# A change to a kernel

A Trainium2 kernel in raw Bass. Each change is traced through the code before it is run; then its result is given, and at the end why.

## The inputs

From the reference program:

~~~python
D_MODEL = 1024
BATCH = 1
SEQ = 256
DEPTH = 2
GRID_W = 64
CTX_LEN = 256
HEAD_DIM = 64
N_HEADS_TOTAL = D_MODEL // HEAD_DIM
A_HEADS = N_HEADS_TOTAL // 2
A_KV_HEADS = A_HEADS // 4
A_REP = A_HEADS // A_KV_HEADS
B_HEADS = N_HEADS_TOTAL // 4
C_HEADS = N_HEADS_TOTAL // 4
DIFF_DIM = HEAD_DIM // 2
WIN_H_MAX = 8
WIN_W = 16
Q_BLOCK = 128
FFN_DIM = ((8 * D_MODEL // 3 + 127) // 128) * 128
ROPE_THETA = 10000.0
EPS = 1e-6
IN_SIZES = (A_HEADS * HEAD_DIM, A_KV_HEADS * HEAD_DIM, A_KV_HEADS * HEAD_DIM,
            B_HEADS * HEAD_DIM, B_HEADS * HEAD_DIM, B_HEADS * HEAD_DIM,
            C_HEADS * HEAD_DIM, C_HEADS * HEAD_DIM, C_HEADS * HEAD_DIM)
IN_COLS = A_HEADS * HEAD_DIM + 2 * A_KV_HEADS * HEAD_DIM + 3 * B_HEADS * HEAD_DIM + 3 * C_HEADS * HEAD_DIM
N_META = 16
BLOCK = 128
N_PAD = BLOCK - N_META
FOX_HEADS = 8
FOX_HEAD_DIM = D_MODEL // 16
FOX_WIDTH = FOX_HEADS * FOX_HEAD_DIM
GLA_HEADS = 4
GLA_WIDTH = D_MODEL // 2
GLA_DK = GLA_DV // 2
def setup_inputs(seed=0):
    out = dict(first_inputs(seed))
    for name, value in second_inputs(seed + 1).items():
        if name != "x":
            out[name + "_2"] = value
    return out
def setup_inputs(seed=0):
    import zlib
    import numpy as np
    out = dict(_drawn_inputs(seed))
    spreads = {}
    factors = {'g_norm1': 8.0,
     'gq_a': 8.0,
     'gk_a': 8.0,
     'gq_b': 8.0,
     'gk_b': 8.0,
     'rpb_b': 8.0,
     'gq_c': 8.0,
     'gk_c': 8.0,
     'lambda_q1': 6.446,
     'lambda_k1': 5.477,
     'lambda_q2': 5.983,
     'lambda_k2': 3.208,
     'g_subln': 22.815,
     'g_norm2': 5.505,
     'conv_b': 5.971,
     'g_gla_out_2': 95.966,
     'g_post_ffn1_2': 24.032,
     'g_pre_ffn2_2': 22.549,
     'g_post_ffn2_2': 45.577,
     'w_alpha_up_2': 4.149,
     'b_alpha_2': 8.0,
     'b_f_2': 64.0,
     'g_pre_ffn1_2': 8.0,
     'g_pre_mix_2': 8.0,
     'g_post_mix_2': 26.657}
    for name, (base, spread) in spreads.items():
        noise = np.random.default_rng([zlib.crc32(name.encode()), seed]).standard_normal(out[name].shape)
        drawn = base * np.exp(spread * noise) if base else spread * noise
        out[name] = __import__('jax').numpy.asarray(drawn.astype(out[name].dtype))
    for name, factor in factors.items():
        out[name] = (out[name] * factor).astype(out[name].dtype)
    return out
~~~

## The kernel

This version passes the check below. Parts that the changes do not touch are left out, as marked.

~~~python
import math
from contextlib import ExitStack
import numpy as np
import concourse.bass as bass
from concourse import mybir
F32 = mybir.dt.float32
F32R = mybir.dt.float32r
I32 = mybir.dt.int32
ALU = mybir.AluOpType
ACT = mybir.ActivationFunctionType
AX = mybir.AxisListType
P = 128
D = 1024
KT = D // P
FT = 22
TX = 256
TC = 256
T1 = TX + TC
# ... lines 19 to 22 left out
RING = 4
CH = KT * P
ADA_RING = 8
AHEAD = 3
GROUP = 3
X0 = T1 - TX
X2 = X0 - NMETA
BANK = 512
NADA = 6 * KT
# ... lines 32 to 37 stand in the diff
MIX_DENSE, MIX = 41, 49
FIRST_GV, FIRST_FV, FIRST_FQK, FIRST_GR, FIRST_GATE = 5, 9, 13, 21, 25
Z_AT, DIAG_AT, EDGE_AT, LEV_AT, FOX_AT, GLA_AT, SILU_AT = 4, 6, 9, 10, 16, 18, 31
# ... lines 41 to 54 left out
def mix_order():
    tail = [("fox", 0), ("dense", 33), ("fox", 1), ("dense", 34), ("fox", 2), ("dense", 35), ("fox", 3), ("dense", 36),
            ("gla", 0), ("dense", 37), ("gla", 1), ("dense", 38), ("dense", 39), ("gla", 2), ("dense", 40), ("gla", 3)]
    return [("dense", i) for i in range(33)] + tail
def first_chunk(j):
    return KT * (j % 2) + j // 2
class Step:
    def __init__(self, i, k, unroll):
# ... lines 63 to 69 stand in the diff
    for i in range(peel):
# ... lines 71 to 77 stand in the diff
        yield Step(turns, k, unroll)
class Stage:
    def __init__(self, name, source, n, tiles, n0, g0):
        self.name, self.source, self.n, self.tiles, self.n0, self.g0 = name, source, n, tiles, n0, g0
def plan():
# ... lines 83 to 92 left out
    stages, n0, g0 = {}, 0, 0
    for name, source, n, tiles in spec:
        stages[name] = Stage(name, source, n, tiles, n0, g0)
# ... lines 96 to 98 left out
def groups(st):
# ... lines 100 to 105 left out
def build_program(nc, io):
    stages, n_chunks = plan()
    row, n_rows = vector_rows()
    ctx = ExitStack()
    with ctx:
        top = [0]
        def sb(name, shape, dtype=F32, at=None):
            size = 4 * int(np.prod(shape[1:]))
            size = -(-size // 32) * 32
            if at is None:
                at = top[0]
                top[0] += size
            return nc.alloc_sbuf_tensor_at(name, [P] + list(shape[1:]), dtype, offset=base + at)
        slab_bytes = 212832
# ... lines 120 to 125 stand in the diff
        wh = sb("wh", [P, RING, CH], F32R)
        wl = sb("wl", [P, RING, CH], F32R)
        ident = sb("ident", [P, P])
# ... lines 129 to 136 left out
        silu_c = sb("silu_c", [P, KT, 2])
# ... lines 138 to 140 left out
        arena = top[0]
        actH = sb("actH", [P, FT, T1], F32R)
        actL = sb("actL", [P, FT, T1], F32R)
        ffn_top = top[0]
# ... lines 145 to 147 left out
        top[0] = ffn_top
        nsq0 = sb("nsq0", [P, KT, T2])
        nrstd0 = sb("nrstd0", [P, 3, T2])
        assert top[0] <= first_top
        top[0] = arena
        nh32 = sb("nh32", [P, KT, T1])
        top[0] = ffn_top + 4 * 2 * T1
        nsq = sb("nsq", [P, 2, T1])
# ... lines 156 to 161 stand in the diff
        qk = sb("qk", [P, 13, T1])
        swapH = sb("swapH", [P, T1], F32R)
        swapL = sb("swapL", [P, T1], F32R)
# ... lines 165 to 178 left out
        top[0] = probs_at
# ... lines 180 to 183 left out
        ada_rows = sb("ada_rows", [P, 4 * P])
        silu_first = sb("silu_first", [P, KT, 32])
        assert top[0] <= probs_at + 16 * 2 * T1
# ... lines 187 to 195 stand in the diff
        actL2 = sb("actL2", [P, FT, T2], F32R)
        y2 = sb("y2", [P, KT, T2])
        silu2 = sb("silu2", [P, 2, T2])
# ... lines 199 to 205 left out
        top[0] = keep
# ... lines 207 to 216 left out
        top[0] = arena
# ... lines 218 to 239 left out
        top[0] = fox_at
# ... lines 241 to 246 left out
        top[0] = max(mix_top, norm2_top, shared_top)
        assert top[0] <= slab_bytes, top[0]
        ps = ctx.enter_context(nc.psum_tensor("ps", [P, 8, BANK], F32))
        def sem(name):
            return ctx.enter_context(nc.semaphore(name))
# ... lines 252 to 258 stand in the diff
        h_split = sem("h_split")
        l_split = sem("l_split")
        chunk_used = sem("chunk_used")
# ... lines 262 to 270 left out
        act_chain = sem("act_chain")
        dve_chain = sem("dve_chain")
        consts_set = sem("consts_set")
# ... lines 274 to 280 stand in the diff
        mod_ready = sem("mod_ready")
        sq_ready = sem("sq_ready")
# ... lines 283 to 312 left out
        pair_pv = sem("pair_pv")
# ... lines 314 to 392 left out
        before = None
# ... lines 394 to 446 left out
        PAIR_STEPS = (40, 20)
# ... lines 448 to 471 left out
        def head_tiles(l):
            tq = T1 if l == 0 else TX
# ... lines 474 to 492 left out
        S = stages
# ... lines 494 to 501 left out
        ADA_GROUPS = NADA // 4
        block = ctx.enter_context(nc.Block())
        @block.sync
        def _(sp):
            sp.dma_start(rows_in[:], io["rows"].rearrange("(g p) c -> p g c", p=P)).then_inc(rows_loaded, 16)
            for j in range(ADA_FIRST):
                if j >= ADA_RING:
                    sp.wait_ge(ada_used, j - ADA_RING + 1)
                if j == RAW_AT:
                    for c in range(EARLY):
                        sp.wait_ge(l_split, c + 1)
                        sp.dma_start(raw[:, c, :], io["w_qk"][0, KT + c]).then_inc(raw_loaded[c], 16)
                sp.dma_start(ada_raw[:, j % ADA_RING, :], io["w_ada"][0, first_chunk(j)]).then_inc(ada_loaded[j % ADA_RING], 16)
            for st in stages.values():
# ... lines 516 to 518 left out
                for s in steps(sp, st.n, 12 if down else RING):
                    if st.n0 == 0 and s.j < EARLY:
                        continue
                    slot = (st.n0 + s.k) % RING
                    sp.wait_ge(l_split, st.n0 + s.j + 1)
# ... lines 524 to 530 left out
                    sp.dma_start(raw[:, slot, 0:size], src).then_inc(raw_loaded[slot], 16)
# ... lines 532 to 537 left out
        def _(pool):
            pool.dma_start(ident[:], io["ident"]).then_inc(tables_loaded, 16)
            for half in range(2):
                ks = slice(KT // 2 * half, KT // 2 * (half + 1))
                for dst, name in ((xT[:, ks, X0:T1], "xT"), (xT[:, ks, 0:TC], "ctxT")):
                    pool.dma_start(dst, io[name].rearrange("(k p) t -> p k t", p=P)[:, ks]).then_inc(x_loaded[half], 16)
            for l in range(2):
# ... lines 545 to 549 left out
                def attention_tables():
                    pool.dma_start(band[:], io["band"]).then_inc(attn_tables, 16)
                    for qt in range(2):
                        for r in range(2):
                            first = 3 - (2 * qt + r)
                            pool.dma_start(bias_b[64 * r:64 * r + 64, qt].rearrange("p h (k c) -> p h k c", c=64),
                                           io["rpb"][l, :, :, first:first + 4, :]).then_inc(attn_tables, 16)
                if l == 0:
                    pool.wait_ge(ada_used, ADA_FIRST)
                else:
                    pool.wait_ge(h_ready, 8 * (2 * l + 1))
                pool.dma_start(blocks[:], io["blocks"]).then_inc(head_tables, 16)
                pool.dma_start(rope[:], io["rope"]).then_inc(head_tables, 16)
                if l == 0:
                    for j in range(ADA_FIRST, NADA):
                        if j >= ADA_FIRST + 2:
                            pool.wait_ge(ada_used, j - 1)
                        pool.dma_start(ada_rest[:, j % 2, :], io["w_ada"][0, j]).then_inc(ada_rest_loaded[j % 2], 16)
# ... lines 568 to 574 left out
                for st in pair_steps(l):
                    pool.wait_ge(pair_inv, st.g + 1)
                    for c in range(2):
                        w = probs[:, st.g % 4, c, 0:st.nk]
                        last = pool.tensor_scalar(w, w, hinv[:, st.g % 4, c:c + 1], lam[:, l, 6:7] if st.m else 1.0, ALU.mult,
# ... lines 580 to 588 stand in the diff
                pool.wait_ge(y_ready, y_tiles[f"down1_{l}"] + 8)
                for dst, name in ((mask[:, T2 - P:T2], "causal"), (lmask[:], "lmask"), (wal[32:48], "wal%d" % l)):
                    src = io["w_alpha"][l].rearrange("r (t c) -> r t c", c=P) if name.startswith("wal") else io[name]
                    pool.dma_start(dst, src).then_inc(mix_tables, 16)
        @block.tensor
        def _(pe):
# ... lines 595 to 600 left out
            def first_group(st, high, low, base, src=(hH, hL), lo=0, T=T2, ks=range(KT)):
                tiles = [((st.n0 + c) % RING, (st.g0 + c) % 4) for c in range(GROUP)]
                for c, (slot, bank) in enumerate(tiles):
                    pe.wait_ge(l_split, RING + st.n0 + c + 1)
                    pe.wait_ge(bank_free[bank], (st.g0 + c) // 4 + 1)
                for k in ks:
                    pe.wait_ge(high, base + k + 1)
# ... lines 608 to 611 left out
                    pe.wait_ge(low, base + k + 1)
                    for slot, bank in tiles:
                        last = pe.matmul(ps[:, bank, lo:T], tile_w(slot, k)[0], src[1][:, k, lo:T], start=False, stop=k == KT - 1)
                        if k == KT - 1:
                            last.then_inc(chunk_used, 1)
            def feature_major(st, T, src=(hH, hL), peel=0, after=None, skip=0, mid=None, lo=0):
                for s in steps(pe, st.n, RING, peel=max(peel, skip > 0)):
                    if isinstance(s.j, int) and s.j < skip:
                        continue
                    slot, bank = (st.n0 + s.k) % RING, (st.g0 + s.k) % 4
                    pe.wait_ge(l_split, RING + st.n0 + s.j + 1)
                    pe.wait_ge(bank_free[bank], s.over(st.g0, 4) + 1)
                    for k in range(KT):
                        last = product(ps[:, bank, lo:T], *tile_w(slot, k), src[0][:, k, lo:T], src[1][:, k, lo:T],
                                       k == 0, k == KT - 1)
                        if mid and isinstance(s.j, int) and s.j == skip and k == 5:
                            late_norm(mid)
                    last.then_inc(chunk_used, 1)
                    if after:
                        after(s)
            def token_major(st, tiles, hook):
                for i, (j, w) in enumerate(groups(st)):
                    slot, banks = (st.n0 + j) % RING, [(st.g0 + j + i) % 4 for i in range(w)]
                    pe.wait_ge(l_split, RING + st.n0 + j + w)
                    for b, bank in enumerate(banks):
                        pe.wait_ge(bank_free[bank], (st.g0 + j + b) // 4 + 1)
                    for t, t0 in enumerate(tiles):
# ... lines 639 to 642 left out
                        if t == len(tiles) - 1:
                            last.then_inc(chunk_used, w)
                        hook(i, t)
            def ada_chunk(bank, t, chunk, pad):
                for k in range(KT):
                    j = 32 * (k % 4)
                    last = pe.matmul(ps[j:j + 32, bank, t * P:(t + 1) * P], pad[:, k, :], chunk[:, k * P:(k + 1) * P],
                                     start=k < 4, stop=k >= 4)
                last.then_inc(ada_used, 1)
            def turn_rows(bank, g, rows):
                for t in range(4):
# ... lines 654 to 678 stand in the diff
                    pe.wait_ge(l_split, RING + st.n0 + s.j + 1)
                    if part == 0:
                        pe.wait_ge(bank_free[bank], s.i + (st.g0 + s.k // 3) // 4 + 1)
                    for k in range(DOWN_PARTS[part]):
                        kk = 8 * part + k
                        if s.k < 3 and (kk == 0 or kk >= FT - 2):
                            pe.wait_ge(actL_ready, p0 + (FT - 2 if kk == 0 else kk + 1))
                        last = product(ps[:, bank, lo:T], *tile_w(slot, k), src[0][:, kk, lo:T], src[1][:, kk, lo:T],
                                       kk == 0, kk == FT - 1)
                    last.then_inc(chunk_used, 1)
# ... lines 689 to 698 left out
            def pair_attention(l):
# ... lines 700 to 720 left out
                def values(st):
# ... lines 722 to 735 left out
                    last.then_inc(pair_pv, 1)
                run = pair_steps(l)
                n, tq = len(run), T1 if l == 0 else TX
# ... lines 739 to 757 left out
            pe.sem_inc(chunk_used, RING)
# ... lines 759 to 768 left out
            for l in range(2):
                tq = T1 if l == 0 else TX
# ... lines 771 to 773 left out
                else:
                    pe.wait_ge(silu_c_ready, 1)
                    for j in range(ADA_FIRST):
                        g, slot = j // 4, j % ADA_RING
                        if j % 4 == 0 and g >= 2:
                            pe.wait_ge(ada_row_ready, g - 1)
                        pe.wait_ge(ada_loaded[slot], 16 * (j // ADA_RING + 1))
                        ada_chunk(3 + g % 2, j % 4, ada_raw[:, slot, :], silu_first)
                        if j % 4 == 3 and g >= 1:
                            pe.wait_ge(ada_row_ready, g)
# ... lines 784 to 789 left out
                    pe.wait_ge(ada_row_ready, ADA_FIRST // 4)
                    turn_rows(6, ADA_FIRST // 4 - 1, ada_rows)
                    first_group(S["k0"], hh_ready, h_ready, 0, T=T1, ks=range(4, KT))
                def rest_ada(h):
# ... lines 794 to 796 left out
                    if h % 2 == 0:
                        pe.wait_ge(ada_row_ready, g)
# ... lines 799 to 835 left out
                for i in range(GROUP, N_HEADT):
                    st, s, bank, (_, _, _, _, T) = head_chunk(l, i)
                    slot = (st.n0 + s.j) % RING
                    pe.wait_ge(l_split, RING + st.n0 + s.j + 1)
# ... lines 840 to 842 left out
                    last.then_inc(chunk_used, 1)
# ... lines 844 to 852 left out
                if l == 0:
                    pe.wait_ge(ada_row_ready, ADA_GROUPS)
# ... lines 855 to 858 left out
                pe.wait_ge(swap_ready, 64 * (l + 1))
                pe.wait_ge(bias_ready, l + 1)
# ... lines 861 to 875 stand in the diff
                    kind, di = ORDER[ci]
                    slot = (st.n0 + ci) % RING
                    pe.wait_ge(l_split, RING + st.n0 + ci + 1)
                    if kind != "dense":
                        out_tiles(kind, di, slot)
# ... lines 881 to 891 left out
                    last.then_inc(chunk_used, 1)
                def out_tiles(kind, j, slot):
                    high, low = (foxHL[:, 0:4], foxHL[:, 4:8]) if kind == "fox" else (glaH[:], glaL[:])
                    pe.wait_ge(*((fox_l, 4 * (l + 1)) if kind == "fox" else (gla_l, l + 1)))
                    for o in range(2):
# ... lines 897 to 904 left out
                        last.then_inc(chunk_used if o else out_psum, 1)
# ... lines 906 to 1044 left out
            for l in range(2):
                def ffn(which):
                    n = norms[f"pre_ffn{which}", l]
                    up, dn = f"up{which}_{l}", f"down{which}_{l}"
# ... lines 1049 to 1062 left out
        def _(act):
# ... lines 1064 to 1068 left out
            def split(st, s, ahead=AHEAD):
                base = st.n0 + ahead
                if isinstance(s.j, int) and base + s.j >= n_chunks:
                    return
                slot = (base + s.k) % RING
# ... lines 1074 to 1082 left out
            def modulated(n):
                base = 8 * split_before[n.idx]
# ... lines 1085 to 1115 left out
            def pair_attention(l):
                tq = T1 if l == 0 else TX
# ... lines 1118 to 1158 left out
            def silus(st, p0, lo):
# ... lines 1160 to 1163 left out
                for s in steps(act, st.n, RING, peel=1):
# ... lines 1165 to 1167 left out
                    pair = s.over(0, 2)
# ... lines 1169 to 1185 left out
            def mix(l):
# ... lines 1187 to 1196 left out
                for ci in range(MIX):
# ... lines 1198 to 1281 left out
                    if u:
                        act.wait_ge(fox_max, u.g + 1)
                        for c in range(2):
                            w = sp[0:u.m, u.i % 3, c, 0:u.nk]
                            last = act.activation(w, w, ACT.Exp, bias=hmax[0:u.m, u.i % 2, c:c + 1], scale=-1.0,
                                                  accum_out=hsum[0:u.m, u.i % 4, c:c + 1])
                        last.then_inc(fox_exp, 1)
                    p, rest = divmod(ci - FOX_AT - 3 - FOX_PER[l], FOX_PER[l])
                    if 0 <= p < 4 and rest == 0:
                        act.wait_ge(fox_pv, 12 * l + FOX_PER[l] * (p + 1))
                        act.activation(foxHL[:, p, lo:], ps[:, 6, lo:T2], ACT.Copy).then_inc(fox_h, 1)
# ... lines 1293 to 1295 left out
                    if ci == SILU_AT + 2:
                        act.wait_ge(gla_m, l + 1)
                        act.wait_ge(fox_pv, FOX_END[l])
                        act.activation(glaH[:, :, lo:], gsb[:, :, lo:], ACT.Copy).then_inc(gla_h, 1)
# ... lines 1300 to 1302 left out
            act.activation(silu_first[:, :, 0:2], silu_c[:], ACT.Copy).then_inc(silu_c_ready, 1)
            for l in range(2):
# ... lines 1305 to 1316 left out
                tq = T1 if l == 0 else TX
# ... lines 1318 to 1329 left out
                def head_high(i):
# ... lines 1331 to 1334 left out
                    act.activation(qkH[:, t, 0:T], qk[:, t, 0:T], ACT.Copy).then_inc(qk_high, 1)
# ... lines 1336 to 1344 left out
                for i in range(N_HEADT):
# ... lines 1346 to 1350 left out
                    if i == 2:
                        act.activation(qk[:, t, 0:T], ps[:, bank, 0:T], ACT.Copy).then_inc(bank_free[bank], 1)
# ... lines 1353 to 1360 left out
                    act.activation(qk[:, t, 0:T], ps[:, bank, 0:T], ACT.Copy).then_inc(bank_free[bank], 1)
                    for t in SUMS.get(i, ())[i == 3:]:
                        head_root(t)
                    for t in TURNS.get(i, ()):
# ... lines 1365 to 1379 stand in the diff
                modulated(n)
                st = S[f"up{l}"]
                p0 = pair0[f"up{l}"]
                def round_act(back, j):
# ... lines 1384 to 1390 stand in the diff
                    wait_tile(st, s)
                    if part == 0 and not (isinstance(pair, int) and pair < 2):
                        act.wait_ge(act32_ready, p0 + pair - 1)
                    tap, b = row["conv_w", l] + 44 + FT * part, row["conv_b", l] + FT * part
                    act.activation(conv[:, r, part, 0:tq], ps[:, bank, 0:tq], ACT.Identity,
                                   bias=cols[:, bass.ds(pair + b, 1)],
                                   scale=cols[:, bass.ds(pair + tap, 1)]).then_inc(conv_mid, 1)
                    if part == 1:
                        if not (isinstance(pair, int) and pair == 0):
# ... lines 1400 to 1405 stand in the diff
                if l == 1:
                    act.wait_ge(meta_loaded, 16)
                for s in steps(act, 24, 12, peel=2):
                    split(st, s)
                    if s.k % 3 == 2:
                        t = s.j // 3
                        act.wait_ge(*after_tile(st, t))
                        if l:
# ... lines 1414 to 1419 stand in the diff
            for l in range(2):
                def ffn(which):
                    up, dn = f"up{which}_{l}", f"down{which}_{l}"
                    lo = norms[f"pre_ffn{which}", l].lo
                    silus(S[up], pair0[up], lo)
# ... lines 1425 to 1447 left out
                for s in steps(act, st.n, RING):
# ... lines 1449 to 1452 left out
                    act.activation(one(y2)(s), ps[:, bank, lo:T2], ACT.Copy,
                                   scale=gains2[:, l, 1, bass.ds(s.j, 1)]).then_inc(bank_free[bank], 1)
# ... lines 1455 to 1463 left out
        def _(dve):
# ... lines 1465 to 1469 left out
            def split(st, s, ahead=AHEAD):
                base = st.n0 + ahead
                if isinstance(s.j, int) and base + s.j >= n_chunks:
                    return
                slot = (base + s.k) % RING
                dve.wait_ge(h_split, base + s.j + 1)
# ... lines 1476 to 1480 left out
            def wait_tile(st, s):
                dve.wait_ge(chunk_used, RING + st.n0 + s.j + 1)
# ... lines 1483 to 1498 left out
            def transition(p, n=None, st=None):
# ... lines 1500 to 1503 left out
                def added(k):
                    dve.wait_ge(post_t, g0 + k + 1)
                    dve.tensor_tensor(xs(k, p.lo), p.nh32[:, k, p.lo:], xs(k, p.lo), ALU.add).then_inc(x_tile, 1)
# ... lines 1507 to 1524 left out
            def last_norm(p):
# ... lines 1526 to 1531 left out
                for q in range(4):
# ... lines 1533 to 1536 left out
                    dve.tensor_tensor(xT[:, t, X0:T1], p.nh32[:, t, p.lo:], xT[:, t, X0:T1], ALU.add).then_inc(last_pair, 1)
# ... lines 1538 to 1547 left out
            def shifted(n, k):
                base = 8 * split_before[n.idx]
                dve.wait_ge(t_ready, base + k + 1)
                dve.wait_ge(hh_ready, base + k + 1)
# ... lines 1552 to 1565 left out
            def add_gated(st, l, gate, T, unroll, then):
                per = unroll // 4 if unroll == 12 else 1
                for s in steps(dve, st.n, unroll, peel=2):
# ... lines 1569 to 1575 left out
                    for t0, tn, c, x0 in segs:
                        x = xT[:, bass.ds(t, 1), x0:x0 + tn].rearrange("p a t -> p (a t)")
                        g = mod[:, bass.ds(t + gate, 1), c:c + 1].rearrange("p a c -> p (a c)")
                        last = dve.scalar_tensor_tensor(x, ps[:, bank, t0:t0 + tn], g, x, ALU.mult, ALU.add)
                    last.then_inc(bank_free[bank], 1)
# ... lines 1581 to 1590 stand in the diff
                                  negate=True).then_inc(pair_max, 1)
            def pair_attention(l):
                tq = T1 if l == 0 else TX
                crs = rtmp[:, 1].rearrange("p a t -> p (a t)")[:, 0:tq]
                run = pair_steps(l)
                n = len(run)
                for i in range(n + 7):
# ... lines 1598 to 1608 left out
                    if 3 <= i < n + 3:
                        st = run[i - 3]
                        dve.wait_ge(pair_pt, st.g + 1)
                        if st.g >= 2:
                            dve.wait_ge(pair_pv, st.g - 1)
# ... lines 1614 to 1624 left out
            def mix(l):
# ... lines 1626 to 1648 left out
                def decays(lev):
                    b = 1 << lev
                    dve.wait_ge(xlev_ready, 8 * l + lev + 1)
                    for c0, n in spans(lev):
                        lo, up = halves(cb[:], c0, n, b)
# ... lines 1654 to 1684 left out
                def edges():
# ... lines 1686 to 1690 left out
                    dve.tensor_tensor(dec[:, 1, :, 0:P], ends[1].to_broadcast([P, 2, P]), cb[:, :, 144:272],
                                      ALU.add).then_inc(dec_in, 1)
# ... lines 1693 to 1706 left out
                def evict_out(pos, kind, j):
                    for o in range(2):
                        t = 2 * j + o
                        bank = 2 + t % 4
                        if o:
                            dve.wait_ge(chunk_used, RING + st.n0 + pos + 1)
# ... lines 1713 to 1856 left out
            link(dve.tensor_tensor(lam[:, :, 4:5], lam[:, :, 3:4], lam[:, :, 2:3], ALU.subtract))
            for l in range(2):
# ... lines 1859 to 1865 stand in the diff
                                           cols[:, r + t0:r + t1].unsqueeze(2).to_broadcast([P, t1 - t0, 2]), ALU.add))
                    for w, name in ((0, "g_norm1"), (1, "g_norm2")):
# ... lines 1868 to 1874 left out
                def ada_rows_of(g, bank):
                    dve.wait_ge(ada_used, 4 * g + 4)
                    if g:
                        dve.wait_ge(ada_turned, g)
                    dve.tensor_copy(ada_rows[:], ps[:, bank, :]).then_inc(ada_row_ready, 1)
# ... lines 1880 to 1882 left out
                def first_modulation(g):
                    dve.wait_ge(ada_turned, g + 1)
                    pair, r, gain = slice(2 * g, 2 * g + 2), row["b_ada", 0], row["g_norm1", 0] + 2 * g
# ... lines 1886 to 1923 left out
                def head_roped(i):
# ... lines 1925 to 1931 left out
                    dve.tensor_tensor(qk[:, t, 0:TX], rtmp[:, b, 0], rtmp[:, b, 1], ALU.add).then_inc(roped, 1)
# ... lines 1933 to 1969 left out
                split(st, Step(0, 3, RING))
                rest_rows(15)
                split(st, Step(0, 4, RING))
                if l == 0:
# ... lines 1974 to 1986 stand in the diff
                add_gated(S[f"out{l}"], l, 16, tq, RING, then=in_out)
                norm(norms["n2", l])
                st = S[f"up{l}"]
                p0 = pair0[f"up{l}"]
                segs = tq // TX
                def rest_act(back, j):
                    dve.wait_ge(actH_ready, p0 + j + 1)
# ... lines 1994 to 2007 stand in the diff
                    y = conv[:, r, part, 0:tq].rearrange("p (s t) -> p s t", s=segs)
                    v = ps[:, bank, 0:tq].rearrange("p (s t) -> p s t", s=segs)
                    dve.scalar_tensor_tensor(y[:, :, 1:TX], v[:, :, 0:TX - 1], cols[:, bass.ds(pair + w0, 1)],
                                             y[:, :, 1:TX], ALU.mult, ALU.add).then_inc(conv_tap, 1)
# ... lines 2012 to 2015 left out
                    if part == 1:
                        dve.drain()
                        dve.sem_inc(conv_done, 1)
                        if not (isinstance(pair, int) and pair == 0):
                            rest_act(s.k // 2 + 1, pair - 1)
                        dve.wait_ge(silu_ready, p0 + pair + 1)
# ... lines 2022 to 2029 stand in the diff
            split(S["up1_0"], Step(0, 1, RING))
            for l in range(2):
# ... lines 2032 to 2036 left out
            for l in range(2):
                def ffn(which):
# ... lines 2039 to 2047 left out
                    for s in steps(dve, st.n, RING, peel=1):
                        if not presplit(st, s, st):
                            split(st, s)
                        pair = s.over(0, 2)
# ... lines 2052 to 2057 left out
                        if not (isinstance(pair, int) and pair < 2):
                            dve.wait_ge(actL_ready, p0 + pair - 1)
# ... lines 2060 to 2064 left out
                        dve.wait_ge(silu_ready, p0 + pair + 1)
# ... lines 2066 to 2085 left out
def constant_tables():
    f = np.float32
    def angles(dim):
# ... lines 2089 to 2095 left out
        return [np.tile(np.repeat(v, 2, axis=1).T, (rep, 1)) for v in (cos, sin)]
# ... lines 2097 to 2114 left out
    lmask[:, GLA_LEVELS] = np.eye(P)
    return {"ident": np.eye(P, dtype=f), "rope": rope.astype(f), "blocks": blocks, "band": band, "causal": causal, "lmask": lmask}
# ... lines 2117 to 2122 stand in the diff
    rows = [a["c"].reshape(8, P), a["c_ctx"].reshape(8, P)]
    def block(v):
        return v.reshape(-1, P)
# ... lines 2126 to 2141 left out
    off = np.clip(c[None] - c[:, None] + 15, 0, 30)
    out["rpb"] = a["rpb_b"][:, :, 4:11, :][:, :, :, off].transpose(0, 3, 1, 2, 4)
    w = a["w_in"]
    qk = np.concatenate([w[:, :, 1536:1792], w[:, :, 0:512], w[:, :, 768:1024], w[:, :, 512:640], w[:, :, 1024:1280],
                         w[:, :, 1792:2048]], axis=2)
# ... lines 2147 to 2153 stand in the diff
    z = np.zeros((2, D, 24), f)
    small = np.concatenate([w[:, :, 1536:1544], z, w[:, :, 2568:2584], z, z, z, z[:, :, :8]], axis=2)
    gla = [w[:, :, 1544:2056], w[:, :, 2584 - 16 - 512:2584 - 16]]
    fox = [w[:, :, at + 128 * p:at + 128 * (p + 1)] for p in range(4) for at in (0, 512)]
    w2 = np.concatenate([small, gla[0], gla[1], w[:, :, 1024:1536], *fox, w[:, :, 2584:3096], w[:, :, 3096:5144]], axis=2)
# ... lines 2159 to 2168 left out
def kernel(**inputs):
# ... lines 2170 to 2173 left out
    arrays, io = {}, {}
    for name, a in {**laid_out(given), **constant_tables()}.items():
        a = np.ascontiguousarray(a)
        arrays[f"in_{name}"] = a
        io[name] = nc.dram_tensor(f"in_{name}", a.shape, mybir.dt.from_np(a.dtype), kind="ExternalInput").ap()
    io["out"] = nc.dram_tensor("out_x", (D, TX), F32, kind="ExternalOutput").ap()
# ... lines 2180 to 2182 left out
~~~

## The check

Each version is built for the chip and then run in the instruction-level simulator with its race detector on. The run must end, and the outputs must be finite and agree with the reference within bounds. A version can fail by a data race, a semaphore race, a deadlock, NaN or inf, wrong values, a read of memory that it has not written, or a refusal by the build. The simulator fills memory that was never written with NaN and refuses most reads of bytes that still belong to an earlier tile. The race detector takes semaphore waits and drains, with what follows from them, as order. Queue order serves between TensorE's matmuls and transposes, except in the row-tile case below; on another engine it does not order a compute instruction's write after an earlier compute instruction's read, whatever the distance. It also counts as data races, when nothing orders them, two engines on one PSUM bank and 32-partition quadrant, reads included; two matmuls from different row tiles of one tiling mode into one bank and quadrant; and two Pool instructions in which different Q7 cores both read or both write the same 16 partitions, the cores being counted from each operand's start partition. A wait on an engine's compute instruction covers its earlier compute instructions. Most reads of SBUF or PSUM bytes last written under another tensor's name are refused, padding included.

## Change 1, to the kernel above

~~~diff
--- before.py
+++ after.py
@@ -32,6 +32,8 @@
 ADA_FIRST = 2 * KT
 EARLY = 3
 RAW_AT = 8
+SUM_OUT, SUM_UP = 7, 18
+SUM_EARLY = SUM_OUT + SUM_UP
 DOWN_PARTS = (8, 8, 6)
 TILES2 = ((0, 16), (16, 128), (144, 128))
 GLA_LEVELS = 7
@@ -63,7 +65,7 @@
         self.i, self.k, self.unroll, self.j = i, k, unroll, i * unroll + k
     def over(self, base, d):
         return self.i * (self.unroll // d) + (base + self.k) // d
-def steps(eng, n, unroll, peel=0):
+def steps(eng, n, unroll, peel=0, tail=0):
     turns = n // unroll
     if turns - peel < 2:
         peel = turns
@@ -71,7 +73,10 @@
         for k in range(unroll):
             yield Step(i, k, unroll)
     if turns > peel:
-        with eng.Fori(peel, turns) as i:
+        with eng.Fori(peel, turns - tail) as i:
+            for k in range(unroll):
+                yield Step(i, k, unroll)
+        for i in range(turns - tail, turns):
             for k in range(unroll):
                 yield Step(i, k, unroll)
     for k in range(n - turns * unroll):
@@ -120,6 +125,7 @@
         slab = ctx.enter_context(nc.sbuf_tensor("slab", [P, slab_bytes // 4], F32))
         base = nc.sbuf_base - slab_bytes if nc.sbuf_base >= slab_bytes else 0
         xT = sb("xT", [P, KT, T1])
+        h_at = top[0]
         hH = sb("hH", [P, KT, T1], F32R)
         hL = sb("hL", [P, KT, T1], F32R)
         raw = sb("raw", [P, RING, CH])
@@ -156,6 +162,15 @@
         nrstd = sb("nrstd", [P, 2, T1])
         assert top[0] <= first_top
         top[0] = arena
+        c_turn = sb("c_turn", [P, 2, 4, P])
+        top[0] = arena + 4 * T1 * SUM_UP
+        weights_a = sb("weights_a", [P, 2, CH])
+        top[0] = arena + 4 * T1 * (FT + SUM_UP)
+        products_a = sb("products_a", [P, 2, 2, 512])
+        assert top[0] == ffn_top
+        weights_b = nc.alloc_sbuf_tensor_at("weights_b", [P, 2, CH], F32, offset=base + h_at)
+        products_b = nc.alloc_sbuf_tensor_at("products_b", [P, 2, 2, 512], F32, offset=base + h_at + 8 * CH)
+        top[0] = arena
         rows_in = sb("rows_in", [P, n_rows // P, P])
         top[0] = arena
         qkL = nc.alloc_sbuf_tensor_at("qkL", [P, 13, T1], F32R, offset=base + top[0])
@@ -187,9 +202,9 @@
         assert top[0] <= pair_top and pair_top <= slab_bytes, (top[0], pair_top)
         shared_top = first_top
         top[0] = shared_top
-        ada_next = sb("ada_next", [P, CH])
-        ada_next_rows = sb("ada_next_rows", [P, 4 * P])
-        silu_pad = sb("silu_pad", [P, KT, 32])
+        c_wide = sb("c_wide", [P, 2, 512])
+        c_sums = sb("c_sums", [P, 2, 2 * NADA])
+        fold = sb("fold", [P, 64])
         assert top[0] <= slab_bytes, top[0]
         top[0] = arena
         actH2 = sb("actH2", [P, FT, T2], F32R)
@@ -252,7 +267,13 @@
         raw_loaded = [sem(f"raw_loaded{s}") for s in range(RING)]
         ada_loaded = [sem(f"ada_loaded{s}") for s in range(ADA_RING)]
         ada_rest_loaded = [sem(f"ada_rest_loaded{s}") for s in range(2)]
-        ada_next_loaded = sem("ada_next_loaded")
+        weights_loaded = [sem(f"weights_loaded{slot}") for slot in range(2)]
+        c_turn_ready = sem("c_turn_ready")
+        c_turned = sem("c_turned")
+        c_wide_ready = sem("c_wide_ready")
+        c_product = sem("c_product")
+        c_summed = sem("c_summed")
+        fold_ready = sem("fold_ready")
         ada_used = sem("ada_used")
         ada_row_ready = sem("ada_row_ready")
         ada_turned = sem("ada_turned")
@@ -274,7 +295,6 @@
         cols_psum = sem("cols_psum")
         cols_ready = sem("cols_ready")
         silu_c_ready = sem("silu_c_ready")
-        pad_set = sem("pad_set")
         lam_prod = sem("lam_prod")
         lam_sum = sem("lam_sum")
         lam_exp = sem("lam_exp")
@@ -580,9 +600,26 @@
                                                   ALU.mult)
                     last.then_inc(pair_scaled, 1)
                 if l == 0:
+                    pool.wait_ge(pair_pv, PAIR_STEPS[0])
+                    for j in range(2):
+                        pool.dma_start(weights_a[:, j, :], io["w_ada"][1, j]).then_inc(weights_loaded[j], 16)
+                    pool.wait_ge(c_wide_ready, 2)
                     for j in range(NADA):
-                        pool.wait_ge(ada_used, NADA + j)
-                        pool.dma_start(ada_next[:], io["w_ada"][1, j]).then_inc(ada_next_loaded, 16)
+                        weights, products = (weights_a, products_a) if j < SUM_EARLY else (weights_b, products_b)
+                        pool.wait_ge(weights_loaded[j % 2], 16 * (j // 2 + 1))
+                        for v in range(2):
+                            if j:
+                                pool.wait_ge(c_summed, 2 * (j - 1) + v + 1)
+                            pool.tensor_tensor(products[:, v], weights[:, j % 2, :].rearrange("p (g k) -> p g k", g=2),
+                                               c_wide[:, v].unsqueeze(1).to_broadcast([P, 2, 512]),
+                                               ALU.mult).then_inc(c_product, 1)
+                        if j + 2 < NADA:
+                            ahead = weights_a if j + 2 < SUM_EARLY else weights_b
+                            pool.wait_ge(c_product, 2 * j + 2)
+                            if j + 2 == SUM_EARLY:
+                                up = stages["up0"]
+                                pool.wait_ge(chunk_used, RING + up.n0 + up.n)
+                            pool.dma_start(ahead[:, j % 2, :], io["w_ada"][1, j + 2]).then_inc(weights_loaded[j % 2], 16)
             pool.wait_ge(h_ready, 24)
             pool.dma_start(xT[:, :, X2:X0], io["metaT"].rearrange("(k p) t -> p k t", p=P)).then_inc(meta_loaded, 16)
             for l in range(2):
@@ -654,25 +691,20 @@
                     last = pe.matmul(ps[:, bank, bass.ds(g * 8 + 2 * t, 2)], rows[:, t * P:(t + 1) * P], ada_sel[:],
                                      start=True, stop=True)
                 last.then_inc(ada_turned, 1)
-            def next_ada_first(s):
-                if s.j >= 4 + GROUP:
+            def widen(s):
+                if s.j:
                     return
-                if s.j == 0:
-                    pe.wait_ge(silu_c_ready, 2)
-                if s.j == 4:
-                    pe.wait_ge(ada_row_ready, ADA_GROUPS + 1)
-                pe.wait_ge(ada_next_loaded, 16 * (s.j + 1))
-                ada_chunk(4, s.k, ada_next, silu_pad)
-                if s.j == 4:
-                    turn_rows(7, 0, ada_next_rows)
-            def next_ada(s):
-                g = s.i + 1
-                if s.k == 0:
-                    pe.wait_ge(ada_row_ready, ADA_GROUPS + g)
-                pe.wait_ge(ada_next_loaded, 16 * (s.j + 4) + 16)
-                ada_chunk(4, s.k, ada_next, silu_pad)
-                if s.k == 0:
-                    turn_rows(7, g - 1, ada_next_rows)
+                pe.wait_ge(c_turn_ready, 1)
+                for v in range(2):
+                    for j in range(4):
+                        last = pe.transpose(ps[:, 4 + 2 * v, j * P:(j + 1) * P], c_turn[:, v, j, :], ident[:])
+                    last.then_inc(c_turned, 1)
+            def fold_sums():
+                pe.wait_ge(fold_ready, 1)
+                pe.wait_ge(c_summed, 2 * NADA)
+                for g in range(2):
+                    last = pe.matmul(ps[64 * g:64 * g + 64, 7, 0:2 * NADA], fold[:], c_sums[:, g, :], start=True, stop=True)
+                last.then_inc(ada_turned, 1)
             def down(st, T, src, p0, lo=0):
                 for s in steps(pe, st.n, 12):
                     slot, bank, part = (st.n0 + s.k) % RING, (st.g0 + s.k // 3) % 4, s.k % 3
@@ -861,15 +893,14 @@
                 next(attention, None)
                 pe.wait_ge(pair_l, 6 * (l + 1))
                 pe.wait_ge(diff_l, 2 * (l + 1))
-                feature_major(S[f"out{l}"], tq, peel=1 - l, after=None if l else next_ada_first)
+                feature_major(S[f"out{l}"], tq, peel=1 - l, after=None if l else widen)
                 n = norms["n2", l]
                 norm(n)
                 first_group(S[f"up{l}"], hh_ready, h_ready, 8 * split_before[n.idx], T=tq)
-                feature_major(S[f"up{l}"], tq, after=None if l else next_ada, skip=GROUP)
+                feature_major(S[f"up{l}"], tq, skip=GROUP)
                 down(S[f"down{l}"], tq, (actH, actL), pair0[f"up{l}"])
                 if l == 0:
-                    pe.wait_ge(ada_row_ready, 2 * ADA_GROUPS)
-                    turn_rows(7, ADA_GROUPS - 1, ada_next_rows)
+                    fold_sums()
             def mix(l):
                 st, n = S[f"mix_{l}"], norms["pre_mix", l]
                 def dense(ci):
@@ -1365,15 +1396,25 @@
                         head_high(t)
                 values_to_sbuf(S[f"v{l}"], v_tok, 4, after_values)
                 pair_attention(l)
-                if l == 0:
-                    act.wait_ge(pad_set, 1)
-                    act.activation(silu_pad[:, :, 0:2], silu_c[:], ACT.Copy).then_inc(silu_c_ready, 1)
+                def sum_products(c, products):
+                    for v in range(2):
+                        act.wait_ge(c_product, 2 * c + v + 1)
+                        for g in range(2):
+                            last = act.activation(products[:, v, g, :], products[:, v, g, :], ACT.Copy,
+                                                  accum_out=c_sums[:, g, bass.ds(2 * c + v, 1)])
+                        last.then_inc(c_summed, 1)
                 n = norms["n2", l]
                 for s in steps(act, 8, RING, peel=2):
                     split(S[f"out{l}"], s)
                     if s.j:
                         act.wait_ge(*after_tile(S[f"out{l}"], s.j - 1))
                         square(n, s.j - 1)
+                    if l == 0 and s.j == 0:
+                        for v in range(2):
+                            act.wait_ge(c_turned, v + 1)
+                            act.activation(c_wide[:, v, :], ps[:, 4 + 2 * v, :], ACT.Copy).then_inc(c_wide_ready, 1)
+                    if l == 0 and s.j:
+                        sum_products(s.j - 1, products_a)
                 act.wait_ge(*after_tile(S[f"out{l}"], KT - 1))
                 square(n, KT - 1)
                 root(n)
@@ -1384,7 +1425,7 @@
                     act.wait_ge(act32_ready, p0 + j + 1)
                     act.activation(actH[:, bass.ds(j, 1), 0:tq].rearrange("p a t -> p (a t)"), act32[:, back % 2, 0:tq],
                                    ACT.Copy).then_inc(actH_ready, 1)
-                for s in steps(act, st.n, RING, peel=1):
+                for s in steps(act, st.n, RING, peel=1, tail=2 * (1 - l)):
                     bank, r, part = (st.g0 + s.k) % 4, (s.k // 2) % 2, s.k % 2
                     pair = s.over(0, 2)
                     split(st, s)
@@ -1400,6 +1441,8 @@
                             round_act(s.k // 2 + 1, pair - 1)
                         act.wait_ge(conv_done, p0 + pair + 1)
                         act.activation(conv[:, r, 1, 0:tq], conv[:, r, 1, 0:tq], ACT.Silu).then_inc(silu_ready, 1)
+                        if l == 0 and not (isinstance(pair, int) and pair >= SUM_UP):
+                            sum_products(pair + SUM_OUT, products_a)
                 round_act(FT - 1, FT - 1)
                 st = S[f"down{l}"]
                 act.preload_act_table_set("natural_log_exp_and_others")
@@ -1414,6 +1457,8 @@
                             gained(norms["pre_ffn1", 0], t)
                         else:
                             square(norms["n1", 1], t)
+                    if l == 0 and s.j < NADA - SUM_EARLY:
+                        sum_products(SUM_EARLY + s.j, products_b)
             split(S["up1_0"], Step(0, 0, RING))
             split(S["up1_0"], Step(0, 1, RING))
             root(norms["pre_ffn1", 0])
@@ -1581,10 +1626,6 @@
                     then(t)
                 dve.drain()
                 dve.sem_inc(x_ready, 8)
-            def next_ada_rows(g):
-                dve.wait_ge(ada_used, g * 4 + (NADA + 4))
-                dve.wait_ge(ada_turned, g + ADA_GROUPS)
-                dve.tensor_copy(ada_next_rows[:], ps[:, 4, :]).then_inc(ada_row_ready, 1)
             def largest(st):
                 dve.wait_ge(pair_s, st.g + 1)
                 dve.tensor_reduce(hmax[:, st.g % 2, :], ps[:, st.scores:st.scores + 2, 0:st.nk], AX.X, ALU.max,
@@ -1859,7 +1900,7 @@
                 dve.tensor_scalar(lam[:, l, 6:7], lam[:, l, 4:5], 0.6 * math.exp(-0.3 * l) - 0.8, None, ALU.add)
             for l in range(2):
                 def modulation(t0, t1, groups):
-                    dve.wait_ge(ada_turned, ADA_GROUPS * l + groups)
+                    dve.wait_ge(ada_turned, ADA_GROUPS + 1 if l else groups)
                     products = ps[:, 7, 2 * t0:2 * t1].rearrange("p (t c) -> p t c", c=2)
                     r = row["b_ada", l]
                     link(dve.tensor_tensor(mod[:, t0:t1], products,
@@ -1974,13 +2015,16 @@
                     modulation(ADA_FIRST, NADA, ADA_GROUPS)
                 pair_attention(l)
                 if l == 0:
-                    dve.memset(silu_pad[:], 0.0).then_inc(pad_set, 1)
+                    for v in range(2):
+                        tiles_of = silu_c[:].rearrange("p (s j) c -> p c j s", s=2)[:, v]
+                        last = dve.tensor_copy(c_turn[:, v].rearrange("p j (s f) -> p j s f", s=2),
+                                               tiles_of.unsqueeze(3).to_broadcast([P, 4, 2, 64]))
+                    last.then_inc(c_turn_ready, 1)
+                    dve.tensor_reduce(fold[:], ident[:].rearrange("p (s f) -> p f s", s=2), AX.X, ALU.add).then_inc(fold_ready, 1)
                 tq = T1 if l == 0 else TX
                 def in_out(t):
                     if t >= 2:
                         add_square(norms["n2", l])
-                    if l == 0 and t == 3:
-                        next_ada_rows(0)
                 def in_down(t):
                     if t >= 2:
                         add_square(norms["n1", 1])
@@ -1994,14 +2038,10 @@
                     one = (slice(None), bass.ds(j, 1), slice(0, tq))
                     dve.tensor_tensor(actL[one].rearrange("p a t -> p (a t)"), act32[:, back % 2, 0:tq],
                                       actH[one].rearrange("p a t -> p (a t)").bitcast(F32), ALU.subtract).then_inc(actL_ready, 1)
-                for s in steps(dve, st.n, RING, peel=2 - l):
+                for s in steps(dve, st.n, RING, peel=1):
                     bank, r, part = (st.g0 + s.k) % 4, (s.k // 2) % 2, s.k % 2
                     pair = s.over(0, 2)
                     split(st, s)
-                    if l == 0 and isinstance(s.j, int) and s.j == RING - 1:
-                        next_ada_rows(1)
-                    if l == 0 and s.k == 0 and not isinstance(s.i, int):
-                        next_ada_rows(s.i)
                     g = 2 * p0 + s.j
                     dve.wait_ge(conv_mid, g + 1)
                     w0 = row["conv_w", l] + FT * part
@@ -2022,8 +2062,6 @@
                         dve.tensor_tensor(act32[:, r, 0:tq], conv[:, r, 0, 0:tq], conv[:, r, 1, 0:tq],
                                           ALU.mult).then_inc(act32_ready, 1)
                 rest_act(FT - 1, FT - 1)
-                if l == 0:
-                    next_ada_rows(ADA_GROUPS - 1)
                 add_gated(S[f"down{l}"], l, 40, tq, 12, then=last_rest if l else in_down)
             rest(norms["pre_ffn1", 0], KT - 1)
             split(S["up1_0"], Step(0, 0, RING))
@@ -2117,6 +2155,8 @@
 def packed(w):
     k, n = w.shape
     return w.reshape(k // P, P, n // P, P).transpose(2, 1, 0, 3).reshape(n // P, P, k)
+def halved(w):
+    return w.T.reshape(NADA, 2, 64, 2, 512).transpose(0, 3, 2, 1, 4).reshape(NADA, P, CH)
 def laid_out(a):
     f = np.float32
     out = {"xT": a["x"][0].T, "ctxT": a["ctx"][0].T, "metaT": a["meta_tokens_2"].T, "w_alpha": a["w_alpha_up_2"]}
@@ -2147,7 +2187,7 @@
     v = np.concatenate([w[:, :, 640:768], w[:, :, 1280:1536], w[:, :, 2048:2304]], axis=2)
     both = lambda w: np.stack([packed(w[l]) for l in range(2)])
     out["w_qk"], out["w_v"] = both(qk), both(v)
-    out["w_ada"], out["w_out"], out["w_down"] = both(a["w_ada"]), both(a["w_out"]), both(a["w_down"])
+    out["w_ada"], out["w_out"], out["w_down"] = np.stack([packed(a["w_ada"][0]), halved(a["w_ada"][1])]), both(a["w_out"]), both(a["w_down"])
     pairs = np.arange(2 * FT).reshape(2, FT).T.ravel()
     out["w_up"] = both(a["w_up"])[:, pairs]
     w = a["w_in_2"]
~~~

### Trace

1. The hunks in order.
 - Constants: SUM_OUT = 7, SUM_UP = 18, SUM_EARLY = 25.
 - `steps` gains `tail`, which unrolls the last turns after the `Fori`.
 - SBUF: c_turn, weights_a and products_a go in the arena, weights_b and products_b over hH. c_wide, c_sums and fold replace ada_next, ada_next_rows and silu_pad.
 - Semaphores: weights_loaded[2], c_turn_ready, c_turned, c_wide_ready, c_product, c_summed and fold_ready are added. ada_next_loaded and pad_set go.
 - Pool: the layer-1 ada load becomes 48 load-and-multiply rounds.
 - PE: `widen` (banks 4 and 6) and `fold_sums` (bank 7) replace the `next_ada` functions.
 - ACT: `sum_products` runs in the out0, up0 and down0 loops, and up0 gets tail 2.
 - DVE: `next_ada_rows` goes, c_turn and fold are built, the `modulation` wait changes, and up0 has peel 1.
 - Host: `halved` lays out w_ada[1].

2. Space. One arena tile is 4*512 = 2048 bytes. weights_a is 2*1024*4 = 8192 bytes from tile 18, so actH tiles 18 to 21. products_a is 2*2*512*4 = 8192 bytes from tile 40, so actL tiles 18 to 21, ending at tile 44, as `assert top[0] == ffn_top` asks. weights_b and products_b take 16384 bytes, exactly hH. The shared part shrinks from 4096+2048+1024 = 7168 to 4096+768+256 = 5120 bytes. Space closes.

3. Is the arithmetic right? `halved` puts output g*64+f and input s*512+k at partition s*64+f, column g*512+k. c_turn[q,v,j,s*64+f] = silu_c[q,4s+j,v]. After the transpose, partition s*64+f, column j*128+q holds input s*512+j*128+q. That matches the weights. `fold` has a one where p % 64 == f, so the matmul adds the two halves s into partition 64g+f. Column 2c+v agrees with `rearrange("p (t c) -> p t c", c=2)`. The matmul is K=128, M=64, N=96 at output partitions 0 and 64, within one bank. The values close.

4. Are the new operands legal? Pool multiplies SBUF by SBUF into SBUF and never touches PSUM, which the Trainium skill's GPSIMD reference forbids. ACT reads banks 4 and 6 only after c_turned 1 and 2. Its Copy with `accum_out` is fp32 on SBUF. Both are legal.

5. Which wait orders bank 7? Pads and `next_ada_rows` are gone together with their waits on ada_used above NADA. ada_turned previously rose by 12 per layer; it now rises 12 times for layer 0 and once in `fold_sums`. `ADA_GROUPS + 1 if l` waits for 13. `fold_sums` waits for c_summed 96 = 2*48. The counts agree.

6. Do the products race with ACT? Round j of Pool waits c_summed >= 2(j-1)+v+1 before it overwrites products[:, v]. ACT waits c_product >= 2c+v+1 before it reads. A weight slot is reloaded after c_product >= 2j+2, and weights_loaded[j % 2] is awaited at 16*(j//2+1), with one DMA in flight per semaphore. No race follows.

7. Do actH and actL overwrite the early buffers too soon? ACT runs `round_act` for tile 18 at pair 19, after sum 24 in its program, and that sum waited c_product 50, so Pool has read weights_a. DVE writes actL tile 18 after actH_ready for that tile, which ACT raises after sum 24. That overlap closes by `dve.wait_ge(actH_ready, p0 + j + 1)`.

8. Which sums fall where? In out0 s.j = 1..7 gives sums 0..6. Up0 has 2*22 = 44 chunks, 11 turns of four. ACT peels turn 0, loops turns 1 to 8, and unrolls 9 and 10. Pair = 2i + k//2. Turn 8, k=3 gives pair 17, and `sum_products(pair + SUM_OUT, products_a)` is sum 24. Pairs 18 to 21 are skipped. Down0 sums 25 + s.j for s.j 0..22, so 25 to 47. All 48 are covered once.

9. Can Pool supply every sum when ACT asks for it? Consider Pool at j = 22: j+2 = 24 < 25, so chunk 24 goes to weights_a slot 0 and Pool continues. At j = 23 it makes product 23, raising c_product to 48. Then j+2 = 25 == SUM_EARLY, so it executes `pool.wait_ge(chunk_used, RING + up.n0 + up.n)`. This stands inside round 23, before the two multiplications of round 24. Chunk 24's weights may have landed, but Pool cannot issue product 24 until that wait passes.

10. What does that wait need? chunk_used starts with RING and rises by one per chunk, as `last.then_inc(chunk_used, 1)` shows. The threshold is reached only when PE has finished all 44 chunks of up0, chunk 43 included.

11. Can PE reach chunk 43 while product 24 is missing? ACT at pair 17, part 1 (chunk 35) raises silu_ready and then calls sum 24. Its first line is `act.wait_ge(c_product, 2 * c + v + 1)`, that is 49. c_product stands at 48, so ACT stops before turn 9. PE may run ahead over the four banks into chunks 36 to 39. Chunk 40 uses chunk 36's bank and waits for its release. Chunk 36 must first be handled by ACT's `act.activation(conv[...], ps[:, bank, 0:tq], ...).then_inc(conv_mid, 1)`, and DVE waits `conv_mid, g + 1` for it. ACT never gets there, so neither the tap on DVE nor the bank release can follow. PE also needs l_split for later chunks, and ACT's `split(st, s)` takes part in that.

12. Could another party raise c_product? Its only increments are the two per round in the Pool loop. Could the chunk_used count already include later stages? PE issues down0 after up0 and is itself blocked, so no. The cycle is Pool round 23 -> PE chunk 43 -> ACT turn 9 and later -> ACT sum 24 -> Pool round 24. It does not depend on timing.

13. Remaining places. `widen` writes banks 4 and 6 after PE waited pair_l, diff_l and c_turn_ready. ACT copies them before its `square` of tile 0, so a later norm on PE comes after the copies. weights_b over hH starts after every up0 matmul, and ACT has waited c_product 96 before it refills hH. The weights_a DMA starts after pair_pv 40; the tensors under those bytes are in lines left out, so nothing is claimed there.

14. Weighing. The arithmetic, space and semaphore totals agree, and no earlier race shows in the printed lines. The certain fault is the wait for the whole of up0 placed one round too early for the last sum that ACT takes inside up0. The forecast is a deadlock in up0 of layer 0, with ACT waiting for c_product 49 and Pool for chunk_used.

Verdict before the run: it deadlocks (chance of passing: 3 in 100).

### Result

The version deadlocked.

~~~text
DeadlockException: Deadlock detected!
simulate(): machine quiescent with 6 timeline(s) still parked — deadlock:
  Core 0: ACT waits for PL, PL waits for PE, PE waits for DVE, DVE waits for ACT.
  The program has branches, so an instruction said to be still to come may never run.
  Core 0: ACT is stuck at I-21398 (FusedRegOps, just before kernel.py:1403): c_product (Sem119) is 48 and must be >= 49. PL I-2021 (TensorTensor, kernel.py:613) would add 1, but comes 2 instructions after I-2018, where PL is stuck; 47 more instructions would add to it.
  Core 0: PL is stuck at I-2018 (DMACopy, kernel.py:622): chunk_used (Sem127) is 69 and must be >= 74. PE I-4871 (Matmult, kernel.py:635) adds 1 on each pass of its loop, and PE is stuck in that loop at I-4933; 249 more instructions would add to it.
  Core 0: PE is stuck at I-4933 (EventSemaphore, just before kernel.py:633): l_split (Sem126) is 69 and must be >= 70. DVE I-18245 (TensorTensor, kernel.py:1521) adds 1 on each pass of its loop, and DVE is stuck in that loop at I-18245; 324 more instructions would add to it.
  Core 0: DVE is stuck at I-18245 (TensorTensor, kernel.py:1521): h_split (Sem125) is 65 and must be >= 66. ACT I-14119 (Activation, kernel.py:1107) adds 1 on each pass of its loop, and ACT is stuck in that loop at I-21398; 288 more instructions would add to it.
  ... the rest is left out
~~~

## Trying a fix

Steps 9 to 12 found it: Pool's chunk_used 74 is 4 + 26 + 44, and ACT's c_product 49 is sum 24. PE actually stops at chunk 39, on l_split 70, because DVE's chunk 36 split needs h_split 66 from ACT. Chunk 25's load must follow product 24.

~~~diff
--- before.py
+++ after.py
@@ -614,10 +614,11 @@
                                                c_wide[:, v].unsqueeze(1).to_broadcast([P, 2, 512]),
                                                ALU.mult).then_inc(c_product, 1)
-                        if j + 2 < NADA:
+                        if j + 2 < NADA and j + 2 != SUM_EARLY:
                             ahead = weights_a if j + 2 < SUM_EARLY else weights_b
                             pool.wait_ge(c_product, 2 * j + 2)
-                            if j + 2 == SUM_EARLY:
+                            if j + 1 == SUM_EARLY:
                                 up = stages["up0"]
                                 pool.wait_ge(chunk_used, RING + up.n0 + up.n)
+                                pool.dma_start(ahead[:, (j + 1) % 2, :], io["w_ada"][1, j + 1]).then_inc(weights_loaded[(j + 1) % 2], 16)
                             pool.dma_start(ahead[:, j % 2, :], io["w_ada"][1, j + 2]).then_inc(weights_loaded[j % 2], 16)
             pool.wait_ge(h_ready, 24)
~~~

Round 23 now loads nothing and round 24 raises c_product to 50 before Pool waits for up0. Chunks 25 and 26 then go to slots 1 and 0 of weights_b, whose earlier loads 23 and 24 were awaited, so each semaphore keeps its count. ACT's sum 25 stands in down0, after its part of up0, so no cycle remains there. Space is unchanged. A race over left-out tensors, hidden until now, is the main risk. Chance of passing: 83 in 100.

The patched version passed the check.

The patched version passed, in the simulator and not on a chip, so product 24 before the wait breaks the cycle. The patch cures the fault: `hH` stays guarded by the same chunk_used wait. It gives up loading chunk 25 ahead of product 24. The forecast's "slots 1 and 0 of weights_b, whose earlier loads 23 and 24" is wrong: those loads went to weights_a; the two semaphores are what they share.

## Why change 1 failed

The deciding rule comes from the code: an engine's in-order stream may not wait for work that needs one of its own later increments. Before the change the layer-1 chunks went to ada_next, which did not lie over `hH`, so their loads needed no wait for the whole of up0. A chip would hang too; the Trainium skill's page on debugging hangs lists unsatisfiable semaphore waits as a cause.

The trace in hindsight. Steps 9, 10 and 12 decided it and hold. One detail of step 11 is false: PE "may run ahead over the four banks into chunks 36 to 39". It finishes chunk 38 and parks before 39, so it does not reach "Chunk 40 uses chunk 36's bank and waits for its release". The closing link is the split, which step 11 named only in passing; DVE's wait on h_split is printed, while the line in ACT's `split` that raises it is left out. The failing run did not reach `fold_sums` or the sums from 25 on; the patched version ran them and passed. It keeps the values and buffers that steps 3 to 8 and 13 accepted, and the weights_a placement that step 13 left open.

To carry over. When an engine's queue gains a wait, such as one that protects a reused buffer before a prefetch, list what that engine still has to produce after the wait, and check that the awaited work does not need it; in this loop, with a lookahead of two, the last product from the old buffer still lay behind the wait.
